# A change to a kernel

A Trainium2 kernel in raw Bass. Each change is traced through the code before it is run; then its result is given, and at the end why.

## The inputs

From the reference program:

~~~python
D_MODEL = 1024
BATCH = 1
SEQ = 256
DEPTH = 4
N_MIXERS = 3
HEAD_DIM = 64
RMS_EPS = 1e-6
NSA_HEADS = 16
NSA_GROUPS = 4
NSA_REP = NSA_HEADS // NSA_GROUPS
NSA_KV = NSA_GROUPS * HEAD_DIM
CMP_BLOCK = 32
CMP_STRIDE = 16
CMP_HIDDEN = 256
SLC_BLOCK = 64
SLC_TOPK = 16
WINDOW = 512
WIN_QBLOCK = 128
NSA_Q_CHUNK = 64
NSA_IN = NSA_HEADS * HEAD_DIM + 6 * NSA_KV + 3 * NSA_HEADS
NSA_SPLITS = [NSA_HEADS * HEAD_DIM + i * NSA_KV for i in range(7)]
MOBA_HEADS = 16
MOBA_BLOCK = 256
MOBA_TOPK = 3
MOBA_Q_CHUNK = 32
CONV_WIDTH = 3
D_FF = -(-8 * D_MODEL // (3 * 256)) * 256
DEPTH_2 = 2
GRID_W = 64
CTX_LEN = 256
Q_BLOCK = 128
ROPE_THETA = 10000.0
LN_EPS = 1e-5
D_FF_2 = 4 * D_MODEL
MLA_HEADS = 8
MLA_Q_RANK = 512
MLA_KV_RANK = 256
MLA_NOPE = 128
MLA_ROPE = 64
MLA_V = 128
NA_HEADS = 16
NA_HEAD_DIM = D_MODEL // NA_HEADS
NA_WIN_ROWS = 8
NA_WIN_COLS = 16
GQA_HEAD_DIM = 128
GQA_Q_HEADS = D_MODEL // GQA_HEAD_DIM
GQA_KV_HEADS = GQA_Q_HEADS // 4
def setup_inputs(seed=0):
    out = dict(first_inputs(seed))
    for name, value in second_inputs(seed + 1).items():
        if name != "x":
            out[name + "_2"] = value
    return out
def setup_inputs(seed=0):
    import zlib
    import numpy as np
    out = dict(_drawn_inputs(seed))
    spreads = {}
    factors = {'norm_final': 3.011,
     'nsa_cmp_pos_k': 6.396,
     'mla_q_norm_2': 8.0,
     'mla_kv_norm_2': 8.0,
     'na_b_qkv_2': 8.0,
     'na_rpb_2': 8.0}
    for name, (base, spread) in spreads.items():
        noise = np.random.default_rng([zlib.crc32(name.encode()), seed]).standard_normal(out[name].shape)
        drawn = base * np.exp(spread * noise) if base else spread * noise
        out[name] = __import__('jax').numpy.asarray(drawn.astype(out[name].dtype))
    for name, factor in factors.items():
        out[name] = (out[name] * factor).astype(out[name].dtype)
    return out
~~~

## The kernel

This version passes the check below. Parts that the changes do not touch are left out, as marked.

~~~python
from contextlib import ExitStack
import concourse.bass as bass
from concourse import mybir
from concourse.alu_op_type import AluOpType as ALU
import numpy as np
ACT = mybir.ActivationFunctionType
F32 = mybir.dt.float32
F32R = mybir.dt.float32r
AX_X = mybir.AxisListType.X
P = 128
D = 1024
S = 256
KD = D // P
HD = 64
GROUPS, REP, HEADS = 4, 4, 16
KV = GROUPS * HD
# ... lines 17 to 32 left out
LAT = slice(S, 2 * S)
CTX = slice(0, S)
ALL = slice(0, 2 * S)
TILES = 16
UC = TILES * P
# ... lines 38 to 53 left out
SLOTS = 3
# ... lines 55 to 78 left out
SMALL = {}
# ... lines 80 to 101 left out
def program(nc, weights, small, x_t, c_rows, ctx_t, na_bias, na_bv, out_t):
    with ExitStack() as ctx:
        def sem(name):
            return ctx.enter_context(nc.semaphore(name))
        def sb(name, shape, dt=F32):
            return ctx.enter_context(nc.sbuf_tensor(name, shape, dt))
        w_hi = sb("w_hi", [P, SLOTS, UC], F32R)
        w_lo_at = nc.sbuf_base
        w_lo = sb("w_lo", [P, SLOTS, UC], F32R)
        w_raw = nc.alloc_sbuf_tensor_at("w_raw", [P, SLOTS, UC], F32, offset=w_lo_at)
        X = sb("X", [P, KD, 2 * S])
# ... lines 113 to 123 left out
        v_sb = sb("v_sb", [P, 4, D])
# ... lines 125 to 127 left out
        t_ring = sb("t_ring", [P, 2, 2 * S])
# ... lines 129 to 131 left out
        gate = sb("gate", [P, 2, 3 * HEADS])
# ... lines 133 to 139 left out
        stat = sb("stat", [P, S // P])
# ... lines 141 to 145 left out
        q_sb, k_sb = qk[:, 0:KD], qk[:, KD:2 * KD]
# ... lines 147 to 153 left out
        ps = ctx.enter_context(nc.psum_tensor("ps", [P, 8, 512], F32))
# ... lines 155 to 165 left out
        ident, ones = col("ident", 0, P), col("ones", 0, P)
        small_loaded, rest_loaded, x_loaded = sem("small_loaded"), sem("rest_loaded"), [sem("x_loaded0"), sem("x_loaded1")]
        landed = [sem(f"landed{i}") for i in range(SLOTS)]
        hi_split, lo_split = sem("hi_split"), sem("lo_split")
        unit_done = sem("unit_done")
        mid_ready = sem("mid_ready")
        taken = {r: sem(f"taken_{r}") for r in "ADE"}
        c_loaded, c_late_loaded, ada_landed = sem("c_loaded"), sem("c_late_loaded"), [sem("ada_landed0"), sem("ada_landed1")]
        ada_sum, c_late_ready = sem("ada_sum"), sem("c_late_ready")
        res_sq, res_acc, sum_done = sem("res_sq"), sem("res_acc"), sem("sum_done")
        std_ready = sem("std_ready")
        ln = {e: sem(f"ln_{e}") for e in ("pair", "shift", "squared", "added", "summed", "mean", "totals", "var", "std",
                                          "recip", "spread")}
        recip_ready, spread_done = sem("recip_ready"), sem("spread_done")
        centered, x_norm = sem("centered"), sem("x_norm")
        normed, norm_hi, operand = sem("normed"), sem("norm_hi"), sem("operand")
        hid_f, hid_h, hid_ready = sem("hid_f"), sem("hid_h"), sem("hid_ready")
        low_copied, gate_scaled, silu_done = sem("low_copied"), sem("gate_scaled"), sem("silu_done")
        dve_step, act_step = sem("dve_step"), sem("act_step")
# ... lines 185 to 191 stand in the diff
        ctx_loaded, rope_ready, mods_ready = sem("ctx_loaded"), sem("rope_ready"), sem("mods_ready")
        low = {e: sem(f"low_{e}") for e in ("squared", "totals", "std", "recip", "spread")}
        low_high = {e: sem(f"low_high_{e}") for e in "qk"}
        low_split = {e: sem(f"low_split_{e}") for e in "qk"}
        na_high = {e: sem(f"na_high_{e}") for e in "qk"}
        na_split = {e: sem(f"na_split_{e}") for e in "qk"}
        bias_loaded = [sem(f"bias_loaded{i}") for i in range(4)]
        bv_loaded, stored, x_final = sem("bv_loaded"), sem("stored"), sem("x_final")
# ... lines 200 to 202 left out
        def raw(u, c):
            return w_raw[:, u % SLOTS, c]
        def unit(cnt, rings, banks=None):
            u, made = cnt.next("unit"), []
            for j, ring in enumerate(rings):
# ... lines 208 to 228 left out
        def causal_pair(tile, q_tile, k_tile, v_of, first, last, gate_at=None, cmp=None):
# ... lines 230 to 313 left out
        NEG_SCALE = {"nsa0": -HD ** -0.5, "nsa1": -HD ** -0.5, "moba0": -HD ** -0.5,
# ... lines 315 to 317 left out
        blk_hi, blk_lo = hid_hi[:, 0:NB], hid_lo[:, 0:NB]
        kg_hi = hid_hi[:, NB:NB + 2 * GROUPS * CS]
        kg_lo = hid_lo[:, NB:NB + 2 * GROUPS * CS]
        G0 = NB + 2 * GROUPS * CS
        GN = 2 * GROUPS * REP * 32
        vg_hi, vg_lo = hid_hi[:, G0:G0 + GN], hid_lo[:, G0:G0 + GN]
# ... lines 324 to 329 stand in the diff
        cq_hi, cq_lo = (h[:, 0:QR * 2 * S].rearrange("p (k t) -> p k t", k=QR) for h in (hid_hi, hid_lo))
        ckv_hi, ckv_lo = (h[:, QR * 2 * S:(QR + KR) * 2 * S].rearrange("p (k t) -> p k t", k=KR) for h in (hid_hi, hid_lo))
        low_row = [p_ring[:, 1, :], p_ring[:, 2, :]]
        low_sq = [k_sb[:, 0, :], k_sb[:, 1, :]]
        turn_cos, turn_sin = k_sb[:, 2, 0:S], k_sb[:, 2, S:2 * S]
        LOW_TOK, LOW_SPREAD = 7, 6
        LOW_RANK = (QR, KR)
        ctx_raw = q_sb[:, 0:KD // 2, :].rearrange("p a (b t) -> p (a b) t", b=2)
# ... lines 338 to 352 left out
        def _(sp):
            def load(at):
# ... lines 355 to 364 left out
                else:
                    wait(sp, unit_done, n - SLOTS + 1)
                    sp.dma_start(raw(n, slice(0, width)), src).then_inc(landed[n % SLOTS], 16)
# ... lines 368 to 381 left out
        def _(pe):
            cnt = Counts()
            n = dict(tile=0, hid=0, ln=0, chain=0, squares=0, res=0, recip=0, unit=None, fresh=None)
            def mm(out, stationary, moving, start, stop):
                return nc.tensor.matmul(out, stationary, moving, start=start, stop=stop)
# ... lines 387 to 389 left out
            def weights_at(c):
                u = n["unit"]
                if u is not None and c.stop > halves(UNIT_WIDTHS[u])[0].stop:
                    wait(pe, lo_split, 2 * u + 2)
                    n["unit"] = None
# ... lines 395 to 401 left out
            def fm_tile(out, slot, tile, x, start, stop):
# ... lines 403 to 406 left out
                xh, xl = x
# ... lines 408 to 416 left out
            def tm(out, slot, cols, xs):
                for k, (xh, xl) in enumerate(xs):
                    c = cols(k)
                    weights_at(c)
                    mm(out, xh, w_hi[:, slot, c], k == 0, False)
                    mm(out, xl, w_hi[:, slot, c], False, False)
                    last = mm(out, xh, w_lo[:, slot, c], False, k == len(xs) - 1)
                return last
            def start_unit(rings):
                u, made = unit(cnt, rings)
                begin(u)
                return u, made
            def start_product(ring, p):
                wait(pe, taken[ring], p - 1)
            def fm_unit(rings, xs, tile_at=None, each=False, between=None):
                u, made = start_unit(rings)
                T = xs[0][0].shape[-1]
                tile_at = tile_at or operand_at
                if (each or n["fresh"] is not None) and len(rings) == 2:
                    for j in range(2):
                        start_product(rings[j], made[j][1])
                    for k, x in enumerate(xs):
                        tile_at(k)
                        for j, (bank, p, (ready, _)) in enumerate(made):
                            last = fm_tile(ps[:, bank, 0:T], u % SLOTS, j * len(xs) + k, x, k == 0, k == len(xs) - 1)
                            if k == len(xs) - 1:
                                last.then_inc(ready, 1)
                        if between:
                            between(k)
                    return
                for j, (bank, p, (ready, _)) in enumerate(made):
                    start_product(rings[j], p)
                    if j and between:
                        between()
                    fm(ps[:, bank, 0:T], u % SLOTS, j * len(xs), xs, tile_at=None if j else tile_at).then_inc(ready, 1)
            def value_part(last_unit, tiles, tokens):
                if not last_unit:
                    last_unit["unit"], last_unit["made"] = start_unit("D" * tiles)
                for tt in tokens:
                    bank, p, (ready, _) = last_unit["made"][tt]
                    start_product("D", p)
                    tm(ps[:, bank, 0:KV], last_unit["unit"] % SLOTS, lambda k: slice(k * KV, (k + 1) * KV), raw_tokens(tt)).then_inc(ready, 1)
            def tm_unit(xs_of, halves, width, ncols):
                u, made = start_unit("D" * len(halves))
                for (bank, p, (ready, _)), (tt, c0) in zip(made, halves):
                    start_product("D", p)
                    tm(ps[:, bank, 0:ncols], u % SLOTS, lambda k: slice(k * width + c0, k * width + c0 + ncols),
                       xs_of(tt)).then_inc(ready, 1)
            def parts(hi, lo, cols=LAT):
# ... lines 466 to 499 left out
            def out_units(src, tile_ready, between=None, begun=0, many=4):
                for i in range(begun, many):
                    fm_unit("DD", src, None if i else lambda k: pe.wait_ge(tile_ready, k + 1), i == 0,
                            between if i == 1 else None)
            def shift_mean(T):
                pe.wait_ge(ln["pair"], n["ln"] + 1)
                mm(ps[:, STAT, 0:T], ones, ln_sum[:, 0:T], True, True).then_inc(ln["shift"], 1)
            def layer_mean(c, bank):
                n["chain"] += 1
                pe.wait_ge(ln["summed"], n["chain"])
                mm(ps[:, bank, 0:c.stop - c.start], ones, ln_sum[:, c], True, True).then_inc(ln["mean"], 1)
# ... lines 511 to 549 left out
                        last = fm_tile(ps[:, q["bank"], 0:S], q["u"] % SLOTS, q["m"] * KD + k, xs[k], k == 0, k == KD - 1)
# ... lines 551 to 606 left out
                            last = fm_tile(ps[:, bank, 0:S], out["unit"] % SLOTS, j * KD + k, src[k], k == 0, k == KD - 1)
# ... lines 608 to 653 left out
            def wide(x, i):
                return x[:, i * GROUPS * CS:(i + 1) * GROUPS * CS].unsqueeze(1).to_broadcast([P, 4, GROUPS * CS])
            def raw_tokens(tt):
                return [(a_hi[:, k, tt * P:tt * P + P], a_lo[:, k, tt * P:tt * P + P]) for k in range(KD)]
            def run_nsa(j):
                operands()
# ... lines 660 to 666 stand in the diff
                N = GROUPS * CS
                def compress(kv, h):
                    u, _ = unit(cnt, "")
                    begin(u)
                    pe.wait_ge(nsa[j]["blocks_ready"], kv + 1)
                    for l in range(8):
                        at = slice((kv * 16 + h * 8 + l) * N, (kv * 16 + h * 8 + l + 1) * N)
                        c = slice(l * CMP_HIDDEN, (l + 1) * CMP_HIDDEN)
                        weights_at(c)
                        out = ps[0:N, CMP_SUM[kv], 0:CMP_HIDDEN]
                        mm(out, blk_hi[:, at], w_hi[:, u % SLOTS, c], h == 0 and l == 0, False)
# ... lines 678 to 698 stand in the diff
                        c = kv * CMP_HIDDEN + m * P
# ... lines 700 to 705 stand in the diff
                   ).then_inc(k_ready, 1)
                start_product("D", vp)
                for g in range(GROUPS):
                    last = tm(ps[:, vb, g * HD:(g + 1) * HD], u % SLOTS, lambda m: slice(2 * P + m * HD, 2 * P + (m + 1) * HD),
# ... lines 710 to 715 stand in the diff
                        c = (b * 2 * REP + t) * 2 * CS
                        last = mm(ps[:, CMP_BANK, c:c + 2 * CS], q_sb[:, t, b * P:(b + 1) * P], k_cmp[:, t // REP, :], True, True)
                last.then_inc(nsa[j]["cmp_scores"], 1)
                window = {}
                def value_half(tt):
                    if tt == 0:
                        window["unit"], window["made"] = start_unit("DD")
                    bank, p, (ready, _) = window["made"][tt]
                    start_product("D", p)
                    tm(ps[:, bank, 0:KV], window["unit"] % SLOTS, lambda k: slice(k * KV, (k + 1) * KV), raw_tokens(tt)).then_inc(ready, 1)
                def beside(i):
# ... lines 727 to 732 stand in the diff
                            for b in range(2):
                                at = 2 * g + b
                                last = nc.tensor.transpose(ps[:, PAIR_T[at // 4], at % 4 * P:at % 4 * P + P],
                                                           p_cmp[:, (b * HEADS + g * REP) * 32:(b * HEADS + g * REP) * 32 + P], ident)
                        last.then_inc(nsa[j]["cmp_t"], 1)
                        value_half(1)
                    if i == 2:
                        pe.wait_ge(nsa[j]["cmp_t_taken"], 2)
                    if i == 3:
                        drained()
                a = parts(a_hi, a_lo)
                pair_attention(f"nsa{j}", a, beside)
                out_units(a, None, begun=1)
            def run_moba(_):
                operands()
                a = parts(a_hi, a_lo, CTX)
                fm_unit("AA", a, between=norm_at)
                pairs("AA", a, KD - 1)
# ... lines 751 to 769 left out
            def gate_up(j, xs):
# ... lines 771 to 781 left out
                for m, (bank, p, (ready, _)) in enumerate(made):
                    fm(ps[:, bank, :], u % SLOTS, m * KD, xs).then_inc(ready, 1)
            def run_ffn(i):
                operands()
                a = wide_parts(CTX)
                before = cnt.n["D"]
                wait(pe, taken["A"], cnt.n["A"])
                for j in range(FT):
                    if j == 1:
                        pe.wait_ge(taken["D"], before)
# ... lines 792 to 796 left out
                def down(k):
# ... lines 798 to 801 left out
                    for h, u in enumerate((u0, u1)):
# ... lines 803 to 807 left out
                        fm(ps[:, bank, :], u % SLOTS, 0, xs, h == 0, h == 1).then_inc(unit_done, 1)
# ... lines 809 to 871 left out
            def run_mlp(i):
# ... lines 873 to 880 left out
                def down(q, many=4, between=None):
                    for j in range(many):
                        fm_unit("DD", hidden(slice(0, T)), None if j else lambda k: wait(pe, hid_ready, hid0 + KD * q + k + 1), False,
# ... lines 884 to 899 left out
            def run_na(_):
# ... lines 901 to 904 left out
                def values_unit():
# ... lines 906 to 925 left out
        def _(act):
            cnt = Counts()
            n = dict(std=0, sum=0, tile=0, normed=0, ln=0, chain=0, squares=0, norm=0, low=0, step=0)
            def step(ins):
                ins.then_inc(act_step, 1)
# ... lines 931 to 940 left out
            def ahead(u):
                if u + 2 < U:
                    split(u + 2)
            def next_unit(rings):
                return unit(cnt, rings)
            def drain(dst, made, rows=slice(0, P), func=None, ring="A", **kw):
# ... lines 947 to 951 left out
                nc.scalar.activation(dst, src, func or ACT.Copy, **kw).then_inc(taken[ring], 1)
            def high_tile(dst, src):
# ... lines 954 to 956 left out
                nc.scalar.copy(dst, src).then_inc(norm_hi, 1)
            def raw_tile(k, gain):
                r = cnt.next("res")
                if gain is not None:
                    n["tile"] += 1
                    nc.scalar.activation(a_hi[:, k, CTX], X[:, k, LAT], ACT.Copy, scale=gain[:, k:k + 1]).then_inc(norm_hi, 1)
                wait(act, res_acc, r - 1)
                nc.scalar.activation(t_ring[:, r % 2, 0:S], X[:, k, LAT], ACT.Square).then_inc(res_sq, 1)
# ... lines 965 to 985 left out
            def layer_units(cols, T, layer, then=None, first="D"):
# ... lines 987 to 990 left out
                c0 = 4 * (n["ln"] - 1)
                for i in range(4):
# ... lines 993 to 997 left out
                    for k in [[], [0, 1, 2, 3], [4, 5], [6, 7]][i]:
                        if k < 4:
                            act.wait_ge(centered, c0 + k + 1)
# ... lines 1001 to 1003 left out
                        nc.scalar.activation(t_ring[:, k % 2, 0:T], X[:, k, cols], ACT.Square).then_inc(ln["squared"], 1)
# ... lines 1005 to 1010 left out
                if not then:
                    for k in range(KD):
                        act.wait_ge(x_norm, x0 + k + 1)
                        nc.scalar.activation(X[:, k, cols], X[:, k, cols], ACT.Identity, bias=col("ln2_b", layer * KD + k),
                                             scale=col("ln2_g", layer * KD + k)).then_inc(x_final, 1)
                    return
                for k in range(KD):
# ... lines 1018 to 1020 left out
                    nc.scalar.activation(t, X[:, k, cols], ACT.Identity, bias=mod_b[:, k, 0:1], scale=mod_g[:, k, 0:1]).then_inc(normed, 1)
                    high_tile(a_hi[:, k, cols], t)
            def stream_layer():
# ... lines 1024 to 1026 left out
                c0 = 4 * (n["ln"] - 1)
                def square(i, k, c):
                    wait(act, ln["added"], r0 + i - 1)
                    nc.scalar.activation(t_ring[:, i % 2, c], X[:, k, c], ACT.Square).then_inc(ln["squared"], 1)
# ... lines 1031 to 1050 left out
                for k in range(4):
                    act.wait_ge(centered, c0 + k + 1)
# ... lines 1053 to 1069 left out
            def attention(name):
                a, items = att[name], ITEMS[name]
                for i in range(len(items) + 3):
# ... lines 1073 to 1080 left out
                    if 0 <= b < len(items):
# ... lines 1082 to 1084 left out
                        nc.scalar.copy(t_ring[:, b % 2, :], ps[:, T0 + b % 2, :]).then_inc(a["t_taken"], 1)
                    b = i - 3
                    if 0 <= b and items[b]["last"]:
                        act.wait_ge(a["pv_done"], b + 1)
                        t = items[b]["tile"]
                        nc.scalar.copy(a_hi[:, t, :], ps[:, O0 + t % 2, :]).then_inc(a["o_hi"], 1)
            def pair_attention(name, beside=None, load_bias=None):
                a, items = att[name], ITEMS[name]
                N, W = len(items), WIDTH[name]
                for i in range(N + 3):
# ... lines 1095 to 1109 left out
                    if 0 <= b < N:
                        for e in range(2):
# ... lines 1112 to 1114 left out
                            nc.scalar.copy(t_pair(name, b)[:, e * W:(e + 1) * W], ps[:, PAIR_T[e], 0:W]).then_inc(a["t_taken"], 1)
                    b = i - 3
                    if 0 <= b and items[b]["last"]:
                        act.wait_ge(a["pv_done"], b + 1)
                        t = items[b]["tile"]
                        nc.scalar.copy(a_hi[:, t, LAT], ps[:, PAIR_O[t % 2], 0:S]).then_inc(a["o_hi"], 1)
            def skip(rings, times=1):
                for _ in range(times):
                    u, _ = next_unit(rings)
                    ahead(u)
            def run_nsa(j):
                s = nsa[j]
                if cnt.n["unit"] == 0:
# ... lines 1128 to 1137 left out
                    residual_deviation()
                    for h in range(2):
                        act.dma_start(c_act[h], c_rows[:, h].rearrange("p (a b) -> p a b", b=S)).then_inc(c_loaded, 16)
                skip("AA", 2)
                act.wait_ge(taken["A"], cnt.n["A"])
                q_spare = q_sb[:, :, S:2 * S].rearrange("p (a e) t -> p a e t", e=2)
# ... lines 1144 to 1153 stand in the diff
                    nc.scalar.activation(gel[:, kv * CMP_HIDDEN:(kv + 1) * CMP_HIDDEN], ps[0:GROUPS * CS, CMP_SUM[kv], 0:CMP_HIDDEN],
                                         ACT.Gelu_apprx_tanh).then_inc(s["gelu"], 1)
                blocks_high(0)
                skip("AA")
                skip("")
                skip("AA")
                blocks_high(1)
                skip("")
# ... lines 1162 to 1184 stand in the diff
                def window_values(tt):
                    bank, p, (ready, count) = made[tt]
                    wait(act, ready, count)
                    nc.scalar.activation(v_sb[:, tt, KV:2 * KV], ps[:, bank, 0:KV], ACT.Copy, scale=stat[:, tt:tt + 1]
                                         ).then_inc(taken["D"], 1)
                act.wait_ge(s["cmp_shifted"], 1)
                nc.scalar.activation(cmp_s, cmp_s, ACT.Exp, scale=HD ** -0.5).then_inc(s["cmp_exp"], 1)
                def beside(i):
                    if i < 2:
                        window_values(i)
                    if i == 0:
                        act.wait_ge(s["cmp_t"], 1)
                        for b in range(2):
                            nc.scalar.copy(v_sb[:, 2, b * 512:(b + 1) * 512], ps[:, PAIR_T[b], :]).then_inc(s["cmp_t_taken"], 1)
                pair_attention(f"nsa{j}", beside)
                if j == 0:
                    act.wait_ge(c_loaded, 32)
                    for c in c_act:
                        ins = nc.scalar.activation(c, c, ACT.Silu)
                        ins.then_inc(ada_sum, 2)
# ... lines 1205 to 1218 left out
            def run_conv(_):
                skip("AD", KD)
                for i in range(4):
                    u, made = next_unit("DD")
                    for k in (2 * i, 2 * i + 1):
                        act.wait_ge(taken["D"], made[k % 2][1] + 1)
                        nc.scalar.copy(by_hi[:, k, :], conv_out[:, k, :]).then_inc(conv_hi, 1)
                    ahead(u)
                mixer_ends(col("norm_ffn", 2 * KD, KD))
            def run_ffn(i):
# ... lines 1229 to 1232 left out
                def gate_up(j):
# ... lines 1234 to 1239 left out
                    nc.scalar.copy(low_slot, ps[:, at, S:2 * S]).then_inc(low_copied, 1)
# ... lines 1241 to 1245 left out
                    nc.scalar.copy(hid_hi[:, (h - h0) * S:(h - h0 + 1) * S], t_ring[:, h % 2, 0:S]).then_inc(hid_h, 1)
# ... lines 1247 to 1249 left out
                def down(k):
# ... lines 1251 to 1254 left out
                    nc.scalar.copy(down_low, ps[:, bank, S:2 * S]).then_inc(low_copied, 1)
# ... lines 1256 to 1284 left out
            def run_mla(_):
# ... lines 1286 to 1288 left out
                def low_tiles(made, ring, dst, gain):
                    for m in range(2):
# ... lines 1291 to 1293 left out
                        nc.scalar.activation(dst[:, m, :], ps[:, bank, :], ACT.Copy, scale=gain[:, m:m + 1]).then_inc(norm_hi, 1)
# ... lines 1295 to 1297 left out
                        nc.scalar.activation(t_ring[:, n["low"] % 2, :], ps[:, bank, :], ACT.Square).then_inc(low["squared"], 1)
                        added.append((ring, p + 1))
                        n["low"] += 1
                def low_deviation(i):
                    act.wait_ge(low["totals"], i + 1)
                    nc.scalar.activation(low_stat[:, i, :], ps[:, LOW_TOK, 4 * i:4 * i + 4], ACT.Sqrt, bias=col("rms_eps"),
                                         scale=1.0 / (P * LOW_RANK[i])).then_inc(low["std"], 1)
                u, made = next_unit("AA")
                low_tiles(made, "A", cq_hi[:, 0:2, :], col("q_norm", 0, 2))
# ... lines 1307 to 1317 left out
                for i in range(2):
                    u, made = next_unit("AAAA")
                    for m in range(4):
                        act.wait_ge(taken["A"], made[m][1] + 1)
                        nc.scalar.copy(a_hi[:, 4 * i + m, :], q_sb[:, 4 * i + m, :]).then_inc(low_high["q"], 1)
# ... lines 1323 to 1328 left out
                for h in range(MLA_H):
                    act.wait_ge(taken["A"], made[h][1] + 1)
                    nc.scalar.copy(k_hi[:, h, :], k_sb[:, h, :]).then_inc(low_high["k"], 1)
                vu, made = next_unit("D" * 8)
                for i, (bank, p, (s_, count)) in enumerate(made):
                    tt, c = divmod(i, 2)
# ... lines 1335 to 1369 left out
            def run_na(_):
                scaled = sm[:, SMALL["na_bq"]]
# ... lines 1372 to 1411 left out
        def _(dve):
# ... lines 1413 to 1426 left out
            def ahead(u):
                if u + 2 < U:
                    split(u + 2)
            def next_unit(rings):
                return unit(cnt, rings)
            def skip(rings, times=1):
                for _ in range(times):
                    u, _ = next_unit(rings)
                    ahead(u)
# ... lines 1436 to 1466 left out
            def scaled(made, dst, ring="A"):
                bank = ready(made)
                return v.tensor_tensor(dst, ps[:, bank, 0:S], r_row[:, :], ALU.mult).then_inc(taken[ring], 1)
            def scaled_unit(dst):
                u, made = next_unit("AA")
                for m in range(2):
                    scaled(made[m], dst(m))
                return u
# ... lines 1475 to 1477 left out
            def scale_mods(layer, chunk, done=None):
                j = (layer * ADA_CHUNKS + chunk) * KD
                ins = v.tensor_scalar(mod[:, j:j + KD, :], mod[:, j:j + KD, :], 1.0, None, ALU.add)
# ... lines 1481 to 1484 left out
            def layer_scales(gname, bname, layer, next_layer, chunk):
                g, b = col(gname, layer * KD, KD), col(bname, layer * KD, KD)
                j = (next_layer * ADA_CHUNKS + chunk) * KD
                shift, scale = mod[:, j:j + KD, :], mod[:, j + KD:j + 2 * KD, :]
# ... lines 1489 to 1506 left out
            def layer_begins(res, cols, T, r0, first="D"):
# ... lines 1508 to 1514 left out
                def shifted(k):
# ... lines 1516 to 1520 left out
                v.tensor_tensor(total, X[:, 0, cols], X[:, 1, cols], ALU.add).then_inc(ln["pair"], 1)
# ... lines 1522 to 1553 left out
            def layer_units(res, cols, T, then=None, first="D"):
# ... lines 1555 to 1558 left out
                residual, shifted = layer_begins(res, cols, T, r0, first)
                total = ln_sum[:, 0:T]
                for i in range(2, 4):
# ... lines 1562 to 1566 left out
                    for m in range(2):
# ... lines 1568 to 1570 left out
                        ins = v.tensor_tensor(total, total, X[:, k + m, cols], ALU.add)
# ... lines 1572 to 1611 left out
            def stream_layer(res):
# ... lines 1613 to 1616 left out
                _, shifted = layer_begins(res, ALL, 2 * S, r0)
# ... lines 1618 to 1625 left out
                    v.scalar_tensor_tensor(x, ps[:, q["bank"], 0:S], mods(*res, q["k"], int(q["c"] == CTX)), x, ALU.mult, ALU.add
                                           ).then_inc(taken[q["ring"]], 1)
                def counted(i, q):
# ... lines 1629 to 1631 left out
                    ins = v.tensor_tensor(total, total, X[:, q["k"], q["c"]], ALU.add)
                    if q["k"] == KD - 1:
                        ins.then_inc(ln["summed"], 1)
# ... lines 1635 to 1693 left out
            def add_square():
# ... lines 1695 to 1697 left out
                v.tensor_tensor(sq_sum, sq_sum, t_ring[:, r % 2, 0:S], ALU.add).then_inc(res_acc, 1)
# ... lines 1699 to 1785 left out
            def values(rings, unit_col, width, add=None):
                u, made = next_unit(rings)
                evict_values(range(len(made)), made, unit_col, width, add)
                ahead(u)
            def evict_values(tokens, made, unit_col, width, add=None):
                for tt in tokens:
                    m = made[tt]
                    bank = ready(m)
                    dst = v_sb[:, tt, unit_col:unit_col + width]
                    if add is None:
                        ins = v.tensor_scalar(dst, ps[:, bank, 0:width], stat[:, tt:tt + 1], None, ALU.mult)
                    else:
                        ins = v.tensor_tensor(dst, ps[:, bank, 0:width], add, ALU.add)
                    ins.then_inc(taken["D"], 1)
            def run_nsa(j):
                s = nsa[j]
                if cnt.n["unit"] == 0:
# ... lines 1803 to 1805 left out
                    split(0)
                    for k in range(KD):
                        if k % (KD // 2) == 0:
                            dve.wait_ge(x_loaded[2 * k // KD], 16)
                        raw_low(k, gain)
                        add_square()
# ... lines 1812 to 1819 stand in the diff
                def add_positions(kv, shifted):
                    for par in range(2):
                        pos = sm[half(par), SMALL["pos"].start + (j * 2 + kv) * 16:SMALL["pos"].start + (j * 2 + kv) * 16 + 16]
                        for pair in range(2):
                            e = 1 - par if shifted else par
                            g = 2 * pair + e
                            if shifted:
                                src = q_sb[half(par), kv * GROUPS + g, S:2 * S]
                            else:
                                src = k_sb[half(par), 4 + kv, pair * S:(pair + 1) * S]
                            src = src.rearrange("p (c o) -> p c o", o=CMP_STRIDE)
                            for late in range(2):
                                at = src[:, late:late + N_CMP, par:CMP_STRIDE:2].rearrange("p c l -> p l c")
# ... lines 1833 to 1862 stand in the diff
                step(v.memset(p_cmp, 0.0))
                skip("")
                dve.wait_ge(s["blocks_ready"], 2)
# ... lines 1866 to 1873 stand in the diff
                k_gel = ps[:, GEL_BANK, 0:2 * N]
                step(v.tensor_copy(kg_hi, k_gel))
                rep = [ps[:, GEL_BANK, (2 + m) * N:(3 + m) * N].rearrange("p (g c) -> p g c", g=GROUPS).unsqueeze(2)
                       .to_broadcast([P, GROUPS, REP, CS]) for m in range(2)]
                for m in range(2):
                    step(v.tensor_copy(v_rep[0][:, m, :, :, 0:CS], rep[m]))
                sync()
                minus(kg_lo, k_gel, kg_hi).then_inc(s["gelu_ready"], 1)
# ... lines 1882 to 1887 stand in the diff
                for r in range(REP):
                    rows = slice(32 * r, 32 * r + 32)
                    ins = v.tensor_copy(v_blk[rows, :, r, :], ps[rows, bank, 0:KV].rearrange("p (g d) -> p g d", g=GROUPS))
                ins.then_inc(taken["D"], 1)
                dve.wait_ge(s["cmp_scores"], 1)
                rows3 = cmp_s.rearrange("p (n c) -> p n c", c=CS)
                for b in range(2):
                    mask = sm[:, SMALL["cmp_mask"].start + b * CS:SMALL["cmp_mask"].start + (b + 1) * CS]
                    mask = mask.unsqueeze(1).unsqueeze(1).to_broadcast([P, 2, REP, CS])
                    for e in range(2):
                        shape = dict(pair=2, e=2, r=REP)
                        to = cmp_s[:, b * S:(b + 1) * S].rearrange("p (pair e r c) -> p pair e r c", **shape)[:, :, e]
                        of = ps[:, CMP_BANK, b * S:(b + 1) * S].rearrange("p (pair r e c) -> p pair r e c", **shape)[:, :, :, e]
# ... lines 1901 to 1904 left out
                v.tensor_tensor(rows3, rows3, cmp_max[:, :].unsqueeze(2).to_broadcast([P, 2 * HEADS, CS]), ALU.subtract
                                ).then_inc(s["cmp_shifted"], 1)
                u, _ = next_unit("DD")
                def beside(i):
# ... lines 1909 to 1922 left out
                    v.tensor_tensor(p_cmp.rearrange("p (n c) -> p n c", c=32)[:, :, 0:CS], rows3,
                                    cmp_sum[:, :].unsqueeze(2).to_broadcast([P, 2 * HEADS, CS]), ALU.mult).then_inc(s["cmp_p"], 1)
# ... lines 1925 to 1945 left out
                    v.tensor_tensor(c, ps[:, ready(made[0]), 0:S], r_sq, ALU.mult).then_inc(taken["A"], 1)
# ... lines 1947 to 1995 left out
                    v.tensor_tensor(both, ps[:, made[0][0]:made[1][0] + 1, 0:S], low_slot, ALU.add).then_inc(taken["A"], 1)
# ... lines 1997 to 2059 left out
            def rope(dst, made, done):
# ... lines 2061 to 2066 left out
                v.tensor_tensor(dst[:, LAT], dst[:, LAT], turned, ALU.add).then_inc(rope_ready, 1)
                dve.wait_ge(rope_ready, done)
            def run_mla(_):
                def low_tiles(i, made, ring, hi, lo, gain):
                    for m in range(2):
# ... lines 2072 to 2081 left out
                        v.tensor_tensor(low_sq[i], low_sq[i], t_ring[:, (n["low"] - 1) % 2, :], ALU.add).then_inc(taken[ring], 1)
# ... lines 2083 to 2094 left out
                low_tiles(0, made, "A", cq_hi[:, 0:2, :], cq_lo[:, 0:2, :], col("q_norm", 0, 2))
# ... lines 2096 to 2110 left out
                def query_low(h):
                    dve.wait_ge(low_high["q"], h + 1)
                    minus(a_lo[:, h, :], q_sb[:, h, :], a_hi[:, h, :]).then_inc(low_split["q"], 1)
                for i in range(2):
                    u, made = next_unit("AAAA")
                    for m in range(4):
                        h = 4 * i + m
                        bank = ready(made[m])
                        v.tensor_tensor(q_sb[:, h, :], ps[:, bank, :], low_row[0], ALU.mult).then_inc(taken["A"], 1)
# ... lines 2120 to 2131 left out
                    v.tensor_tensor(pe_sb[:, m, LAT], ps[:, bank, LAT], turn_cos, ALU.mult).then_inc(taken["A"], 1)
# ... lines 2133 to 2146 left out
                def key_low(h):
                    dve.wait_ge(low_high["k"], h + 1)
                    minus(k_lo[:, h, :], k_sb[:, h, :], k_hi[:, h, :]).then_inc(low_split["k"], 1)
                u, made = next_unit("A" * 8)
                for h in range(MLA_H):
                    bank = ready(made[h])
                    v.tensor_tensor(k_sb[:, h, :], ps[:, bank, :], low_row[1], ALU.mult).then_inc(taken["A"], 1)
# ... lines 2154 to 2162 left out
            def run_mlp(i):
# ... lines 2164 to 2185 left out
                for at in range(3):
# ... lines 2187 to 2191 left out
                    for q in range(4):
                        u, made = next_unit("DD")
                        for m in range(2):
# ... lines 2195 to 2197 left out
                            if at == 0:
                                ins = v.tensor_copy(y, ps[:, bank, 0:T])
                            else:
                                ins = v.tensor_tensor(y, ps[:, bank, 0:T], y, ALU.add)
                            ins.then_inc(taken["D"], 1)
# ... lines 2203 to 2229 left out
            def run_na(_):
# ... lines 2231 to 2233 left out
                for i in range(4):
# ... lines 2235 to 2238 left out
                    for m in range(2):
# ... lines 2240 to 2242 left out
                        minus(k_lo[:, k, :], k_sb[:, k, :], na_k_hi[k]).then_inc(na_split["k"], 1)
                for i in range(4):
                    u, made = next_unit("AA")
                    ahead(u)
                    for m in range(2):
# ... lines 2248 to 2250 left out
                        minus(na_q_lo[:, k, :], q_sb[:, k, LAT], na_q_hi[:, k, :]).then_inc(na_split["q"], 1)
# ... lines 2252 to 2271 left out
def _tiles(w, kt, mt):
    m = w.shape[1] // (P * mt)
    t = w.reshape(kt, P, m, mt, P).transpose(2, 1, 3, 0, 4)
    return list(t.reshape(m, P, kt * mt * P))
def _cols(w, width):
    kt, m = w.shape[0] // P, w.shape[1] // width
    return list(w.reshape(kt, P, m, width).transpose(2, 1, 0, 3).reshape(m, P, kt * width))
def _units(i):
    cat = np.concatenate
    heads = [(2 * pair + e) * REP + r for pair in range(2) for r in range(REP) for e in range(2)]
    head_cols = np.concatenate([np.arange(h * HD, (h + 1) * HD) for h in heads])
    swap = np.arange(ROPE) ^ 16
    for stage_name, j in PROGRAM:
        if stage_name == "nsa":
            w = i["nsa_w_in"][j]
            q = HEADS * HD
# ... lines 2288 to 2298 stand in the diff
            yield from _cols(parts[5], KV)
            yield from _tiles(i["nsa_w_out"][j][head_cols], KD, 2)
        elif stage_name == "moba":
            w = i["moba_w_in"][j]
            yield from _tiles(w[:, 0:2 * D], KD, 2)
            yield from _cols(w[:, 2 * D:], KV)
            yield from _tiles(i["moba_w_out"][j], KD, 2)
        elif stage_name == "conv":
            w = i["conv_w_in"][j]
            c, u = w[:, D:2 * D].reshape(D, KD, 1, P), w[:, 2 * D:].reshape(D, KD, 1, P)
            yield from _tiles(cat([c, u], axis=2).reshape(D, 2 * D), KD, 2)
            yield from _tiles(w[:, 0:D], KD, 2)
            yield from _tiles(i["conv_w_out"][j], KD, 2)
        elif stage_name == "ffn":
            g, u = (i[n][j].reshape(D, FT, 1, P) for n in ("ffn_w_gate", "ffn_w_up"))
            yield from _tiles(cat([g, u], axis=2).reshape(D, 2 * D_FF), KD, 2)
# ... lines 2315 to 2397 left out
    for at, (kind, _) in enumerate(STREAM):
# ... lines 2399 to 2416 left out
~~~

## The check

Each version is built for the chip and then run in the instruction-level simulator with its race detector on. The run must end, and the outputs must be finite and agree with the reference within bounds. A version can fail by a data race, a semaphore race, a deadlock, NaN or inf, wrong values, a read of memory that it has not written, or a refusal by the build. The simulator fills memory that was never written with NaN and refuses most reads of bytes that still belong to an earlier tile.

## Change 1, to the kernel above

~~~diff
--- before.py
+++ after.py
@@ -185,7 +185,8 @@
         att = {n: {e: sem(f"{n}_{e}") for e in ("s_ready", "s_taken", "exp_done", "p_ready", "t_ready",
                                                 "t_taken", "pv_done", "o_hi", "o_ready")}
                for n in ("nsa0", "nsa1", "moba0", "mla0", "na0")}
-        nsa = [{e: sem(f"{e}{j}") for e in ("shifted", "blocks", "blocks_hi", "blocks_ready", "gelu", "gelu_t", "gelu_ready", "cmp_scores",
+        nsa = [{e: sem(f"{e}{j}") for e in ("shifted", "blocks", "blocks_hi", "blocks_ready", "gelu", "gelu_t", "gelu_ready", "gates_copied",
+                                            "gates_t", "gates", "cmp_scores",
                                             "cmp_shifted", "cmp_exp", "cmp_p", "cmp_t", "cmp_t_taken")}
                for j in range(2)]
         conv_hi, conv_ready = sem("conv_hi"), sem("conv_ready")
@@ -324,6 +325,8 @@
         cmp_s = pe_sb[:, 0, :]
         gel = k_sb[0:GROUPS * CS, 4, 0:2 * CMP_HIDDEN]
         GEL_BANK = 4
+        GATE_BANK = 5
+        gates_t = t_ring[0:3 * HEADS, 0, 0:S]
         c_act = [X[:, KD // 2 * j:KD // 2 * (j + 1), CTX] for j in range(2)]
         ada_w = pe_sb[:, 1:5, :].rearrange("p (s a) n -> p s (a n)", s=2)
         p_cmp = k_sb[:, 6:8, :].rearrange("p a n -> p (a n)")
@@ -660,7 +663,7 @@
                 a = parts(a_hi, a_lo, CTX)
                 fm_unit("AA", a, between=norm_at)
                 fm_unit("AA", a)
-                for _ in range(4):
+                for _ in range(3):
                     fm_unit("AA", a)
                 def values_unit():
                     tm_unit(raw_tokens, [(0, 0), (1, 0)], KV, KV)
@@ -678,21 +681,12 @@
                         mm(out, blk_lo[:, at], w_hi[:, u % SLOTS, c], False, False)
                         last = mm(out, blk_hi[:, at], w_lo[:, u % SLOTS, c], False, h == 1 and l == 7)
                     last.then_inc(unit_done, 1)
-                compress(0, 0)
-                fm_unit("AA", a)
-                compress(0, 1)
-                fm_unit("AA", a)
-                compress(1, 0)
+                for kv in range(2):
+                    for h in range(2):
+                        compress(kv, h)
+                        if (kv, h) != (1, 1):
+                            fm_unit("AA", a)
                 values_unit()
-                compress(1, 1)
-                u, [(gb, gp, (g_ready, _)), (kb, kp, (k_ready, _)), (vb, vp, (v_ready, _))] = start_unit("AAD")
-                start_product("A", gp)
-                for tt in range(2):
-                    c0 = 2 * P + 2 * HD
-                    last = tm(ps[:, gb, tt * 3 * HEADS:(tt + 1) * 3 * HEADS], u % SLOTS,
-                              lambda k: slice(c0 + k * 3 * HEADS, c0 + (k + 1) * 3 * HEADS),
-                              raw_tokens(tt))
-                last.then_inc(g_ready, 1)
                 pe.wait_ge(nsa[j]["gelu"], 2)
                 for kv in range(2):
                     for m in range(2):
@@ -700,6 +694,17 @@
                         last = nc.tensor.transpose(ps[:, GEL_BANK, (2 * kv + m) * N:(2 * kv + m + 1) * N], gel[:, c:c + P],
                                                    ident[0:N, 0:N])
                 last.then_inc(nsa[j]["gelu_t"], 1)
+                u, [(gb, gp, (g_ready, _)), (kb, kp, (k_ready, _)), (vb, vp, (v_ready, _))] = start_unit("AAD")
+                start_product("A", gp)
+                c0 = 2 * P + 2 * HD
+                for k, (xh, xl) in enumerate(a):
+                    c = slice(c0 + k * 3 * HEADS, c0 + (k + 1) * 3 * HEADS)
+                    weights_at(c)
+                    out = ps[0:3 * HEADS, gb, 0:S]
+                    mm(out, w_hi[:, u % SLOTS, c], xh, k == 0, False)
+                    mm(out, w_hi[:, u % SLOTS, c], xl, False, False)
+                    last = mm(out, w_lo[:, u % SLOTS, c], xh, False, k == KD - 1)
+                last.then_inc(g_ready, 1)
                 pe.wait_ge(nsa[j]["gelu_ready"], 2)
                 start_product("A", kp)
                 fm(ps[:, kb, 0:WIDE], u % SLOTS, 0, [(wide(kg_hi, m), wide(kg_lo, m)) for m in range(2)]
@@ -710,6 +715,11 @@
                               [(vg_hi[:, (m * GROUPS + g) * P:(m * GROUPS + g + 1) * P],
                                 vg_lo[:, (m * GROUPS + g) * P:(m * GROUPS + g + 1) * P]) for m in range(2)])
                 last.then_inc(v_ready, 1)
+                pe.wait_ge(nsa[j]["gates_copied"], 1)
+                for tt in range(2):
+                    last = nc.tensor.transpose(ps[:, GATE_BANK, tt * 3 * HEADS:(tt + 1) * 3 * HEADS], gates_t[:, tt * P:(tt + 1) * P],
+                                               ident[0:3 * HEADS, 0:3 * HEADS])
+                last.then_inc(nsa[j]["gates_t"], 1)
                 pe.wait_ge(taken["A"], kp + 1)
                 for b in range(2):
                     for t in range(2 * REP):
@@ -727,6 +737,7 @@
                     if i == 0:
                         value_half(0)
                         pe.wait_ge(nsa[j]["cmp_shifted"], 1)
+                        pe.wait_ge(nsa[j]["gates"], 1)
                     if i == 1:
                         pe.wait_ge(nsa[j]["cmp_p"], 1)
                         for g in range(GROUPS):
@@ -1144,10 +1155,10 @@
                 for e in range(2):
                     act.dma_start(q_spare[half(1 - e), :, e, :],
                                   k_sb[half(e), 4:6, :].rearrange("p a (b t) -> p (a b) t", b=2)).then_inc(s["shifted"], 16)
-                skip("AA", 3)
+                skip("AA", 2)
                 def blocks_high(kv):
                     c = slice(kv * NB // 2, (kv + 1) * NB // 2)
-                    act.wait_ge(s["blocks"], 2 * kv + 2)
+                    act.wait_ge(s["blocks"], kv + 3)
                     nc.scalar.copy(blk_hi[:, c], blk_f[:, c]).then_inc(s["blocks_hi"], 1)
                 def gelu(kv, u):
                     act.wait_ge(unit_done, u + 1)
@@ -1162,23 +1173,27 @@
                 skip("AA")
                 gelu(0, cnt.n["unit"] - 2)
                 skip("")
+                skip("AA")
+                u, _ = next_unit("")
+                gelu(1, u)
+                ahead(u)
                 skip("DD")
-                skip("")
-                gelu(1, cnt.n["unit"] - 1)
                 u, made = next_unit("AAD")
                 bank, p, (ready, count) = made[0]
                 wait(act, ready, count)
-                for tt in range(2):
-                    ins = nc.scalar.activation(gate[:, tt, :], ps[:, bank, tt * 3 * HEADS:(tt + 1) * 3 * HEADS], ACT.Sigmoid,
-                                               scale=stat[:, tt:tt + 1])
-                ins.then_inc(taken["A"], 1)
+                nc.scalar.copy(gates_t, ps[0:3 * HEADS, bank, 0:S]).then_inc(s["gates_copied"], 1)
                 bank, p, (ready, count) = made[1]
                 wait(act, ready, count)
                 for e in range(2):
                     for pair in range(2):
                         g = 2 * pair + e
                         ins = nc.scalar.copy(k_cmp[half(e), pair, e * CS:(e + 1) * CS], ps[half(e), bank, g * CS:(g + 1) * CS])
-                ins.then_inc(taken["A"], 1)
+                ins.then_inc(taken["A"], 2)
+                act.wait_ge(s["gates_t"], 1)
+                for tt in range(2):
+                    ins = nc.scalar.activation(gate[:, tt, :], ps[:, GATE_BANK, tt * 3 * HEADS:(tt + 1) * 3 * HEADS], ACT.Sigmoid,
+                                               scale=stat[:, tt:tt + 1])
+                ins.then_inc(s["gates"], 1)
                 ahead(u)
                 u, made = next_unit("DD")
                 ahead(u)
@@ -1812,8 +1827,6 @@
                     dve.wait_ge(rest_loaded, 16)
                     split(1)
                 norm_row()
-                for kv in range(2):
-                    ahead(scaled_unit(lambda pair: k_sb[:, 4 + kv, pair * S:(pair + 1) * S]))
                 v_rep = [h.rearrange("p (m g r c) -> p m g r c", m=2, g=GROUPS, r=REP) for h in (vg_hi, vg_lo)]
                 blocks = blk_f.rearrange("p (kv l g c) -> p kv l g c", kv=2, l=16, g=GROUPS)
                 step(v.memset(blk_f.rearrange("p (n c) -> p n c", c=CS)[:, :, N_CMP:CS], 0.0))
@@ -1833,30 +1846,42 @@
                                 ps_ = pos[:, late * 8:late * 8 + 8].unsqueeze(2).to_broadcast([HD, 8, N_CMP])
                                 ins = v.tensor_tensor(blocks[half(par), kv, late * 8:late * 8 + 8, g, 0:N_CMP], at, ps_, ALU.add)
                     ins.then_inc(s["blocks"], 1)
-                def query(i):
-                    ahead(scaled_unit(lambda m: q_sb[:, 2 * i + m, 0:S]))
                 def keys(br):
                     return scaled_unit(lambda pair: k_sb[:, 2 * br + pair, 0:S])
                 def blocks_low(kv):
                     c = slice(kv * NB // 2, (kv + 1) * NB // 2)
                     dve.wait_ge(s["blocks_hi"], kv + 1)
                     minus(blk_lo[:, c], blk_f[:, c], blk_hi[:, c]).then_inc(s["blocks_ready"], 1)
-                query(0)
+                def compressed(kv):
+                    return lambda pair: k_sb[:, 4 + kv, pair * S:(pair + 1) * S]
+                def unit_around(dst, between):
+                    u, made = next_unit("AA")
+                    scaled(made[0], dst(0))
+                    between(u)
+                    scaled(made[1], dst(1))
+                    ahead(u)
+                def first_positions(kv):
+                    dve.wait_ge(taken["A"], 2 * kv + 2 + before)
+                    add_positions(kv, False)
+                def moved_positions(kv):
+                    dve.wait_ge(s["shifted"], 32)
+                    add_positions(kv, True)
+                def queries(i):
+                    return lambda m: q_sb[:, 2 * i + m, 0:S]
+                before = cnt.n["A"]
+                ahead(scaled_unit(compressed(0)))
                 sync()
-                dve.wait_ge(taken["A"], cnt.n["A"])
-                add_positions(0, False)
-                query(1)
-                dve.wait_ge(s["shifted"], 32)
-                add_positions(0, True)
-                query(2)
+                unit_around(compressed(1), lambda u: first_positions(0))
+                unit_around(queries(0), lambda u: first_positions(1))
+                unit_around(queries(1), lambda u: moved_positions(0))
                 blocks_low(0)
-                add_positions(1, False)
-                query(3)
-                add_positions(1, True)
+                unit_around(queries(2), lambda u: moved_positions(1))
+                skip("")
+                ahead(scaled_unit(queries(3)))
                 step(v.memset(vg_hi.bitcast(F32), 0.0))
                 skip("")
+                blocks_low(1)
                 ahead(keys(0))
-                blocks_low(1)
                 step(v.memset(vg_lo.bitcast(F32), 0.0))
                 skip("")
                 ahead(keys(1))
@@ -1866,8 +1891,8 @@
                 step(v.memset(v_sb[:, 3, :], 0.0))
                 if j == 0:
                     step(v.memset(k_cmp[:, :, :], 0.0))
-                values("DD", 0, KV)
-                skip("")
+                values_unit, made = next_unit("DD")
+                evict_values(range(2), made, 0, KV)
                 u, made = next_unit("AAD")
                 N = GROUPS * CS
                 dve.wait_ge(s["gelu_t"], 1)
@@ -1882,6 +1907,7 @@
                 for m in range(2):
                     ins = minus(v_rep[1][:, m, :, :, 0:CS], rep[m], v_rep[0][:, m, :, :, 0:CS])
                 ins.then_inc(s["gelu_ready"], 1)
+                ahead(values_unit)
                 ahead(u)
                 v_blk = v_sb[:, 3, :].rearrange("p (g r d) -> p g r d", g=GROUPS, r=REP)
                 bank = ready(made[2])
@@ -2288,11 +2314,12 @@
             parts = [w[:, q + n * KV:q + (n + 1) * KV] for n in range(6)]
             yield from _tiles(parts[0], KD, 2)
             yield from _tiles(parts[1], KD, 2)
-            yield from _tiles(w[:, head_cols], KD, 2)
+            q_units = _tiles(w[:, head_cols], KD, 2)
             k1, v1 = ([*_cols(i[name][j][0:D], CMP_HIDDEN), *_cols(i[name][j][D:2 * D], CMP_HIDDEN)]
                       for name in ("nsa_cmp_k_w1", "nsa_cmp_v_w1"))
-            yield from [k1[0], *_tiles(parts[2], KD, 2), k1[1], *_tiles(parts[4], KD, 2)]
-            yield from [v1[0], *_cols(parts[3], KV), v1[1]]
+            yield from [*q_units[0:3], k1[0], q_units[3], k1[1]]
+            yield from [*_tiles(parts[2], KD, 2), v1[0], *_tiles(parts[4], KD, 2), v1[1]]
+            yield from _cols(parts[3], KV)
             k2 = i["nsa_cmp_k_w2"][j]
             yield cat([*_tiles(cat([k2, k2], axis=1), 2, 1), *_cols(i["nsa_cmp_v_w2"][j], HD),
                        *_cols(w[:, q + 6 * KV:], 3 * HEADS)], axis=1)
~~~

### Trace

1. Hunks in order.
- Semaphores `gates_copied`, `gates_t`, `gates` are added for each nsa instance.
- `GATE_BANK = 5` and `gates_t = t_ring[0:48, 0, 0:256]` are added.
- TensorE: three query units instead of four; then compress and AA units alternate, then the values unit. The gelu transposes move ahead of the AAD unit. The gate product becomes [48, 256]. Two transposes go into bank 5, with a wait on `gates` in `beside(0)`.
- ScalarE: skips are reordered, the `blocks` threshold becomes kv+3, gates are copied and later passed through sigmoid, and `taken["A"]` rises by 2 at once.
- VectorE: position adds move between the two products of a unit; splits are reordered.
- `_units`: the weight order changes.

2. Do the weights match the consumers? From `_units`: 0 parts0, 1 parts1, 2-4 q0-q2, 5 k1[0], 6 q3, 7 k1[1], 8 parts2, 9 v1[0], 10 parts4, 11 v1[1], 12 parts3, 13 AAD. TensorE: AA, AA, three AA, compress(0,0), AA, compress(0,1), AA, compress(1,0), AA, compress(1,1), values, AAD. These agree. AAD was unit 13 before as well, so a width table indexed by unit keeps its odd entry in place.

3. ScalarE units: skip 0,1; skip 2,3; `blocks_high(0)`; 4 AA; 5 ""; 6 AA; `blocks_high(1)`; 7 ""; 8 AA. At `gelu(0, cnt.n["unit"] - 2)` the count is 9, so the unit is 7, which is compress(0,1). Then 9 "", 10 AA, `next_unit("")` = 11, `gelu(1, 11)` = compress(1,1), 12 DD, 13 AAD. Correct.

4. VectorE units: compressed(0) 0, compressed(1) 1, queries(0) 2, queries(1) 3, queries(2) 4, skip 5, queries(3) 6, skip 7, keys(0) 8, skip 9, keys(1) 10, the kept `skip("")` 11, values 12, AAD 13. Ring kinds match everywhere. Split order is 2, 3, ... 13, then `ahead(values_unit)` = 14 and `ahead(u)` = 15, still ascending.

5. Does `blocks` mean the right thing? The increments are first(0) 1, first(1) 2, moved(0) 3, moved(1) 4. `act.wait_ge(s["blocks"], kv + 3)` gives 3 for kv 0, when both adds of kv 0 are in, and 4 for kv 1. VectorE's `blocks_low` waits on `blocks_hi`, so its own earlier writes are visible too.

6. Same-engine read after write on VectorE: the Trainium skill warns that the drain does not protect it. first(0) reads `k_sb[:, 4]` after `taken["A"]` reaches before+2, the two products of unit 0. first(1) waits for before+4, units 0 and 1. The pad memset is covered by `sync()`. moved(kv) reads `q_sb[..., S:2S]` after `shifted` 32, two DMAs of 16, the full count. The queries written nearby go to `0:S`, disjoint bytes.

7. Can VectorE stall a cycle by waiting mid-unit? In unit 3 it waits for `shifted`; ScalarE issues those DMAs after `taken["A"]` reaches before+4, already given, and after splits 2 and 3. `blocks_low(0)` needs `blocks_high(0)`, which follows ScalarE splits 4 and 5; load 5 needs `unit_done` 3, reached without more from VectorE than split 2. In unit 4 moved(1) needs nothing new; split 6 follows `blocks_high(0)`. Split 9 on VectorE needs ScalarE past `blocks_high(1)`, needing `blocks` 4, given in unit 4. compress(1,0), unit 9, needs `blocks_ready` 2, given before keys(0). No cycle.

8. Late part: `gelu(1, 11)` needs `unit_done` 12; compress(1,1) needs split 11, supplied by both engines at `ahead(9)`. ScalarE split 13 follows; load 13 needs `unit_done` 11. Values unit 12 needs split 12 from `ahead(10)`. TensorE then waits `gelu` 2, transposes, and starts AAD with split 13. VectorE evicts values, waits `gelu_t`, raises `gelu_ready` to 2 and only then waits on splits 14 and 15. ScalarE reaches split 15 after `gates_t`, which TensorE signals after the v product. That product needs `gelu_ready` and ring D, both already served. Closed.

9. Does the single `then_inc(taken["A"], 2)` starve anything? `start_product("A", kp)` asks for kp-1 = gp, meaning every product before the gates, those of this stage all taken by VectorE. `pe.wait_ge(taken["A"], kp + 1)` asks for gp+2, exactly what the double increment gives. Because ScalarE waits for the k product first, its increment also comes after all of VectorE's A increments, so no mixed value can meet a wait.

10. Gate arithmetic: stationary `w_hi[:, slot, c]` has 48 columns and moving `xh` has 256 tokens, giving ps[0:48, gb, 0:256]. Three products accumulate over eight k with start at k == 0 and stop at k == 7. The copy reads rows 0:48 only. Each transpose takes [48,128] with a 48×48 identity into [128,48]; columns 0:96 of bank 5 are written in full before the sigmoid. `scale=stat[:, tt:tt+1]` is again per token. Correct values.

11. `gates_t` in `t_ring`: earlier readers are VectorE's square sums, far behind in its queue, ordered through its splits feeding AAD. ScalarE overwrites `t_ring` later only after waiting on `gates_t`. Who orders readers of `gate`? ScalarE's later exp and `cmp_exp` increments follow the sigmoids in its strict FIFO, which the Trainium skill states for ScalarE, and attention consumers depend on those. The exact gate reads are left out.

12. Is gel safe over `k_sb[:, 4]`? gelu(0) follows `unit_done` 8, so compress(0,1), so `blocks_ready` 1, so `shifted` 32 and first(0), moved(0). The DMA source and the reads are over. gelu(1) writes the same row, further columns.

13. Gel transposes into bank 4: before, the lo split of AAD followed the value eviction on VectorE and ordered it ahead of the transposes. Now nothing orders the eviction of unit 12 before them. If ring D held bank 4, this would be a race. The ring banks are left out. TensorE calls `value_half(0)` (ring D) before waiting for `gates` on bank 5, which suggests that D is elsewhere than 5, and rings reuse after two products, so a pair of banks. No printed line puts 4 in D.

14. Bank 5: an earlier user by compress would be closed by `gelu` 2. Scores go to `CMP_BANK`, whose number is left out; were it 5, the write could meet the sigmoid's read. The new wait on `gates` in `beside(0)` covers later attention banks; banks written before that are not printed.

15. Weighing: orders, counts, thresholds and shapes all agree. The riskiest new access is the transposes into bank 5, ordered before by `gates_copied` and released by `pe.wait_ge(nsa[j]["gates"], 1)`. The remaining risk is an unseen bank number, which would be a data race. The forecast is a pass.

Verdict before the run: it passes the check (chance of passing: 76 in 100).

### Result

The version passed the check. It also gave the right result on a Trainium2 chip.

## Why change 1 passed

A near version failed with a data race:

~~~text
RaceCondition: Single-core race (core 0)
READ(v_sb) without proper synchronization with prior op WRITE(v_sb) which is DVE instruction #54, but this READ is only synchronized with DVE instructions through #49.
Prior Instruction I-20676 : DVE TensorTensor wait:S[shifted0]>=32 out=[dt.float32@v_sb_set+2064:[[4096, 64], [64, 8], [1, 15]]] in=[dt.float32@qk_set+768:[[8192, 64], [2, 8], [16, 15]], dt.float32@sm_set+535:[[1403, 64], [1, 8], [0, 15]]] op=AluOpType.add 
Current Instruction I-16961 : ACT TensorCopy wait:S[blocks0]>=2 out=[dt.float32r@hid_both_set:[[11264, 128], [1, 1024]]] in=[dt.float32@v_sb_set+2048:[[4096, 128], [1, 1024]]]  update:S[blocks_hi0]++1
~~~

From that version to this one:

~~~diff
--- before.py
+++ after.py
@@ -1159,5 +1159,5 @@
                 def blocks_high(kv):
                     c = slice(kv * NB // 2, (kv + 1) * NB // 2)
-                    act.wait_ge(s["blocks"], 2 * kv + 2)
+                    act.wait_ge(s["blocks"], kv + 3)
                     nc.scalar.copy(blk_hi[:, c], blk_f[:, c]).then_inc(s["blocks_hi"], 1)
                 def gelu(kv, u):
~~~

The change reorders VectorE's position adds. Each `add_positions` ends with `ins.then_inc(s["blocks"], 1)`. Before, the order was first and moved for kv 0, then first and moved for kv 1, so `2 * kv + 2` was right. Now it is `first_positions(0)` 1, `first_positions(1)` 2, `moved_positions(0)` 3, `moved_positions(1)` 4. Block kv is complete only at kv + 3, and `act.wait_ge(s["blocks"], kv + 3)` asks for exactly that.

The near version kept `2 * kv + 2`, which asks for 2 at kv 0. Its message names the pair. The ACT copy with `wait:S[blocks0]>=2` reads 1024 floats per partition of `v_sb` from offset 2048. DVE instruction #54, an add that waits `S[shifted0]>=32`, writes inside that range, and the copy is synchronized only through #49. That add belongs to `moved_positions(0)`, which the count of 2 does not cover. For kv 1 both formulas give 4.

The deciding rule comes from the code and the message: a counting wait covers only the increments issued up to its value, so the threshold must follow the new order. The passing version was clean in the simulator and right on the chip; the near version on a chip is not run.

The trace in hindsight. The forecast was right, and step 5 decided it: counts 1 to 4 and thresholds 3 and 4. Step 7 has one false clause: `unit_done` 3 "reached without more from VectorE than split 2". Unit 2's two products also wait, through `start_product`, for `taken["A"]` at before+3 and before+4, so VectorE must finish unit 1, with `first_positions(0)` between its products; no cycle follows. Step 11 rests the `gate` reads on later ScalarE increments and on readers that are left out, so the print does not settle it. Steps 13 and 14 rested on left-out bank numbers. The clean run reports no race at banks 4 or 5. Step 15 ranks bank 5 as riskiest, while the near version broke at the `blocks` wait.

To carry over. When a change reorders producers that share one counting semaphore, list the increments in the new order and recompute each consumer's threshold from the last write it needs.
